# A change to a kernel

A Trainium2 kernel in Tile for eight cores. Each change is traced through the code before it is run; then its result is given, and at the end why.

## The inputs

From the reference program:

~~~python
D_MODEL = 1024
BATCH = 1
SEQ = 1024
DEPTH = 1
RET_HEADS = 4
RET_DK = 256
RET_DV = 512
RET_CHUNK = 128
RET_QK_W = RET_HEADS * RET_DK
RET_V_W = RET_HEADS * RET_DV
ATT_GROUPS = ((128, 1), (512, 4), (2048, 16))
N_ATT_GROUPS = len(ATT_GROUPS)
ATT_HEADS_PER_GROUP = 4
ATT_HEAD_DIM = 128
ATT_GROUP_W = ATT_HEADS_PER_GROUP * ATT_HEAD_DIM
N_ATT_HEADS = N_ATT_GROUPS * ATT_HEADS_PER_GROUP
REL_BUCKETS = 32
REL_MAX_DIST = 2048
D_FF = 4 * D_MODEL
N_BRANCHES = 2
RMS_EPS = 1e-6
GN_EPS = 1e-5
ROPE_BASE = 10000.0
IN_SIZES = ([RET_QK_W, RET_QK_W, RET_V_W, RET_V_W]
            + [ATT_GROUP_W] * (3 * N_ATT_GROUPS)
            + [D_MODEL] * N_BRANCHES)
IN_COLS = sum(IN_SIZES)
IN_OFFSETS = [sum(IN_SIZES[:i + 1]) for i in range(len(IN_SIZES) - 1)]
kernel_name = "hybrid_retention_dilated_attn_block"
_drawn_inputs = setup_float32
def setup_float32(seed: int = 0) -> dict:
    key = jax.random.key(0)
    ks = jax.random.split(key, 18)
    nrm = jax.random.normal
    f32 = jnp.float32
    return {
        "x": nrm(ks[0], (BATCH, SEQ, D_MODEL), f32),
        "c": nrm(ks[1], (BATCH, D_MODEL), f32),
        "w_ada": nrm(ks[2], (DEPTH, D_MODEL, 6 * D_MODEL), f32) * D_MODEL ** -0.5,
        "b_ada": nrm(ks[3], (DEPTH, 6 * D_MODEL), f32) * 0.02,
        "norm1_g": 1.0 + 0.02 * nrm(ks[4], (DEPTH, D_MODEL), f32),
        "w_in": nrm(ks[5], (DEPTH, D_MODEL, IN_COLS), f32) * D_MODEL ** -0.5,
        "rel_bias": nrm(ks[6], (REL_BUCKETS, N_ATT_HEADS), f32) * 0.5,
        "ret_gn_g": 1.0 + 0.02 * nrm(ks[7], (DEPTH, RET_V_W), f32),
        "ret_gn_b": 0.02 * nrm(ks[8], (DEPTH, RET_V_W), f32),
        "w_ret_out": nrm(ks[9], (DEPTH, RET_V_W, D_MODEL), f32) * RET_V_W ** -0.5,
        "w_att_out": nrm(ks[10], (DEPTH, ATT_GROUP_W, D_MODEL), f32) * ATT_GROUP_W ** -0.5,
        "w_o": nrm(ks[11], (DEPTH, D_MODEL, D_MODEL), f32) * D_MODEL ** -0.5,
        "norm2_g": 1.0 + 0.02 * nrm(ks[12], (DEPTH, D_MODEL), f32),
        "w_ff1": nrm(ks[13], (DEPTH, D_MODEL, D_FF), f32) * D_MODEL ** -0.5,
        "w_ff2": nrm(ks[14], (DEPTH, D_FF, D_MODEL), f32) * D_FF ** -0.5,
        "norm_f_g": 1.0 + 0.02 * nrm(ks[15], (D_MODEL,), f32),
    }
def setup_float32(seed=0):
    import zlib
    import numpy as np
    out = dict(_drawn_inputs(seed))
    spreads = {}
    factors = {'norm1_g': 5.291,
     'ret_gn_g': 21.418,
     'ret_gn_b': 21.525,
     'norm2_g': 13.749,
     'norm_f_g': 21.063,
     'rel_bias': 14.762}
    for name, (base, spread) in spreads.items():
        noise = np.random.default_rng([zlib.crc32(name.encode()), seed]).standard_normal(out[name].shape)
        drawn = base * np.exp(spread * noise) if base else spread * noise
        out[name] = __import__('jax').numpy.asarray(drawn.astype(out[name].dtype))
    for name, factor in factors.items():
        out[name] = (out[name] * factor).astype(out[name].dtype)
    return out
def setup_inputs():
    return {k: jnp.asarray(v).astype(jnp.bfloat16) for k, v in setup_float32(0).items()}
~~~

## The kernel

This version passes the check below. Parts that the changes do not touch are left out, as marked.

~~~python
import contextlib
import math
import numpy as np
import ml_dtypes
from concourse import mybir, bass
from concourse.libnrt import PhysicalAddress, get_dma_mask_from_physical, logical_to_physical_core_id
BF = mybir.dt.bfloat16
F32 = mybir.dt.float32
AF = mybir.ActivationFunctionType
ALU = mybir.AluOpType
AX = mybir.AxisListType
G8 = [list(range(8))]
NEG = -1e30
POOL = mybir.EngineType.Pool
MANUAL = True
def input_shard_spec():
    return {
        "w_ff1": (None, None, "hbm"),
        "w_ff2": (None, "hbm", None),
    }
def _bucket(dist):
    d = np.maximum(dist, 1).astype(np.float32)
    large = 16 + (np.log(d / np.float32(16)) / np.float32(math.log(2048 / 16)) * np.float32(16)).astype(np.int32)
    large = np.minimum(large, 31)
    return np.where(dist < 16, dist, large)
R1N, R2N = 1152, 384
def _consts():
    bf = ml_dtypes.bfloat16
    oh = np.zeros((33, R1N + 2 * R2N), np.float32)
    def fill(col, bucket_dist, valid):
        if valid:
            oh[int(_bucket(np.array([bucket_dist]))[0]), col] = 1.0
        else:
            oh[32, col] = NEG
    for y in range(R1N):
        m = 639 - y
        fill(y, m, 0 <= m <= 128)
    for y in range(R2N):
        m = 255 - y
        fill(R1N + y, m * 4, 0 <= m <= 128)
        fill(R1N + R2N + y, (m // 4) * 16, m >= 0 and m % 4 == 0 and m // 4 <= 128)
    ident = np.eye(128, dtype=np.float32)
    J = ident[::-1]
    caus = (np.arange(128)[None, :] >= np.arange(128)[:, None]).astype(np.float32)
    cst = np.concatenate([ident, J, caus, np.ones((128, 128), np.float32)], axis=1)
    rot = np.zeros((8, 128, 4, 512), np.float32)
    flag = np.zeros((8, 128, 1), np.float32)
# ... lines 48 to 50 left out
    for r in range(8):
        p, h = r % 2, r // 2
        lg = np.log1p(-(2.0 ** (-5.0 - h)))
        ang = (np.float32(1) * (p * 512 + i).astype(np.float32))[None, :] * inv.astype(np.float32)[:, None]
        c, s = np.cos(ang.astype(np.float64)), np.sin(ang.astype(np.float64))
        qd, kd = np.exp(lg * (i - 256)), np.exp(lg * (256 - i)) / 16.0
        rot[r, :, 0], rot[r, :, 1] = c * qd, s * qd
        rot[r, :, 2], rot[r, :, 3] = c * kd, s * kd
        flag[r] = math.exp(lg * 512) if p else 0.0
        hm[r] = 0.0 if p else NEG
    return oh.astype(bf), cst.astype(bf), rot.astype(bf), np.concatenate([flag, hm], axis=2)
def _target(arm, tr):
    lg = int(arm.logical)
    ph = logical_to_physical_core_id(lg - lg % 8 + tr, arm.node_id_4, trn_type="TRN2")
    return PhysicalAddress.from_phys(ph), get_dma_mask_from_physical(arm.pa.phys, ph)
def _mask0(r):
    ph = [logical_to_physical_core_id(i, 0, trn_type="TRN2") for i in (r, 0)]
    return get_dma_mask_from_physical(*ph)
def kernel(tc, ins, outs):
    nc = tc.nc
    PE, DV, AC, GP, SY = nc.tensor, nc.vector, nc.scalar, nc.gpsimd, nc.sync
    pid = nc.partition_id()
    p_ = pid % 2
    h_ = pid // 2
    x = ins["x"][0]
    w_in = ins["w_in"][0].rearrange("(k p) c -> p k c", p=128)
    w_ada = ins["w_ada"][0].rearrange("(k p) c -> p k c", p=128)
    oh_d, cst_d, rot_d, fh_d = [nc.inline_tensor(a, name=n) for a, n in zip(_consts(), ["c_oh", "c_cst", "c_rot", "c_fh"])]
    rscr = nc.dram_tensor("rscr", (1, R1N + 2 * R2N), BF)
    with contextlib.ExitStack() as es:
        P = es.enter_context(tc.sbuf_pool(name="keep", bufs=1))
        pmm = es.enter_context(tc.psum_pool(name="pmm", bufs=5))
        ph1 = contextlib.ExitStack()
        psx_cm = contextlib.ExitStack()
        psx = psx_cm.enter_context(tc.psum_pool(name="psx", bufs=1))
        sb = ph1.enter_context(tc.sbuf_pool(name="ph1", bufs=1))
        if MANUAL:
            es.enter_context(tc.manual_schedule())
        def mm():
            return pmm.tile([128, 512], F32, name="mm", tag="mm")
        def tr(n=512):
            return pmm.tile([128, n], BF, name="tr", tag="mm")
        hist = []
        def load(out, in_, depth=4):
            i = SY.dma_start(out=out, in_=in_)
            i = getattr(i, "ins", i)
            if len(hist) >= depth:
                tc.add_manual_dep(i, hist[len(hist) - depth].name, mybir.DependencyInfo(mybir.DependencyClass.Sync, mybir.DependencyReason.DATA), reason="queue depth")
            hist.append(i)
        crow = sb.tile([1, 1024], BF, name="crow")
        AC.dma_start(out=crow[:], in_=ins["c"][:, :])
        xh = sb.tile([128, 4, 1024], BF, name="xh", tag="xh")
        wad1 = sb.tile([128, 8, 256], BF, name="wad1", tag="wad1")
        for i in range(2):
            SY.dma_start(out=xh[:, 2 * i:2 * i + 2, :], in_=x[bass.ds(p_ * 512 + i * 256, 256), :].rearrange("(b p) c -> p b c", p=128))
            if i == 0:
                SY.dma_start(out=wad1[:], in_=w_ada[:, :, bass.ds(pid * 256, 256)])
        cst = P.tile([128, 512], BF, name="cst")
        vrow = sb.tile([56, 128], BF, name="vrow")
        AC.dma_start(out=cst[:], in_=cst_d[:, :])
        AC.dma_start(out=vrow[0:48, :], in_=ins["b_ada"][0].rearrange("(k p) -> k p", p=128))
        AC.dma_start(out=vrow[48:56, :], in_=ins["norm1_g"][0].rearrange("(k p) -> k p", p=128))
        ident, J, caus, ones = cst[:, 0:128], cst[:, 128:256], cst[:, 256:384], cst[:, 384:512]
        vrow2 = sb.tile([24, 128], BF, name="vrow2")
        fh = P.tile([128, 2], F32, name="fh")
        flag, hm = fh[:, 0:1], fh[:, 1:2]
        oh = sb.tile([33, R1N + 2 * R2N], BF, name="oh", tag="oh")
        rb = sb.tile([33, 3], BF, name="rb")
        DV.memset(rb[:], 1.0)
        def small_loads(n):
            if n == 0:
                SY.dma_start(out=oh[:], in_=oh_d[:, :])
                SY.dma_start(out=rb[0:32, :].unsqueeze(2), in_=ins["rel_bias"].rearrange("b (g h) -> b g h", g=3)[:, :, bass.ds(h_, 1)])
                return
            SY.dma_start(out=fh[:], in_=fh_d[bass.ds(pid, 1)].rearrange("o p a -> (o p) a"))
            for r0, ap, n in ((0, ins["norm2_g"][0], 8), (8, ins["ret_gn_g"][0, bass.ds(h_ * 512, 512)], 4),
                              (12, ins["ret_gn_b"][0, bass.ds(h_ * 512, 512)], 4), (16, ins["norm_f_g"][:], 8)):
                SY.dma_start(out=vrow2[r0:r0 + n, :], in_=ap.rearrange("(k p) -> k p", p=128))
        mhalf = P.tile([128, 2], F32, name="mhalf")
        DV.memset(mhalf[:], -0.5)
        one1 = P.tile([1, 1], BF, name="one1")
        DV.memset(one1[:], 1.0)
        wt = P.tile([128, 512], BF, name="wt")
        DV.memset(wt[:], 0.25)
        warm = P.tile([128, 1], F32, name="warm")
        AC.activation(warm[:], mhalf[:, 0:1], AF.Tanh)
        watt = P.tile([128, 8, 9, 128], BF, name="watt", tag="RA")
        wret = P.tile([128, 8, 1536], BF, name="wret", tag="RB")
        ATT0 = 6144
        order = [(1, 1), (2, 1), (0, 1), (1, 2), (2, 2), (0, 2), (0, 0), (1, 0), (2, 0)]
        slot = {gp: n for n, gp in enumerate(order)}
        def load_att(gp):
            g, part = gp
            load(watt[:, :, slot[gp], :], w_in[:, :, bass.ds(h_ * 128 + (ATT0 + (3 * g + part) * 512), 128)])
        cps = mm()
        for k in range(8):
            PE.matmul(cps[:, k:k + 1], crow[:, k * 128:(k + 1) * 128], one1[:], start=True, stop=True)
        th = sb.tile([128, 8], F32, name="th")
        AC.activation(th[:], cps[:, 0:8], AF.Tanh, scale=0.5)
        sc = P.tile([128, 8], BF, name="sc")
        DV.scalar_tensor_tensor(sc[:], th[:], 1.0, cps[:, 0:8], ALU.add, ALU.mult)
        def keep_warm(n, cols=512):
            m = psx.tile([128, 1536], F32, name="S", tag="S")
            for _ in range(n):
                PE.matmul(m[:, 0:cols], wt[:, 0:128], wt[:, 0:cols], start=True, stop=True)
        keep_warm(10)
        vc = P.tile([128, 56], F32, name="vc")
        vc2 = P.tile([128, 24], F32, name="vc2")
        def modulation_mm(w, ntile, name):
            m = mm()
            for j in range(ntile):
                for k in range(8):
                    PE.matmul(m[:, j:j + 1], w[:, k, j * 128:(j + 1) * 128], sc[:, k:k + 1], start=(k == 0), stop=(k == 7))
            mine = P.tile([128, ntile], F32, name="modmine" + name)
            def out():
                i = DV.tensor_scalar(mine[:], m[:, 0:ntile], 0.5, None, ALU.mult)
                return getattr(i, "ins", i)
            return mine, out
        def modulation_gather(mine, dst, stream):
            with tc.collective(replica_groups=G8, shared_outs=[dst], sems=1, stream=stream) as cc:
                inc = cc.remote_dma_broadcast_einops(dst, mine[:], remote_sem=cc.sems[0], repeat="R p f -> S p R f")
                cc.wait_inc(cc.sems[0], inc, acquire=[dst])
        sqt = [P.tile([128, 1024], BF, name="sq%d" % i) for i in range(2)]
        ssx = sb.tile([128, 4], F32, name="ssx")
        rsx = sb.tile([128, 4], F32, name="rsx")
        def x_sq(i):
            AC.activation(sqt[0][:], xh[:, 2 * i, :], AF.Square, scale=1.0 / 32, accum_out=ssx[:, 2 * i:2 * i + 1])
            DV.scalar_tensor_tensor(sqt[1][:], xh[:, 2 * i + 1, :], 1.0 / 1024, xh[:, 2 * i + 1, :], ALU.mult, ALU.mult, accum_out=ssx[:, 2 * i + 1:2 * i + 2])
            GP.tensor_scalar(ssx[:, 2 * i:2 * i + 2], ssx[:, 2 * i:2 * i + 2], 1e-6, None, ALU.add)
            GP.tensor_tensor(rsx[:, 2 * i:2 * i + 2], ssx[:, 2 * i:2 * i + 2], mhalf[:, 0:2], ALU.pow)
        def x_scale(b, eng):
            if eng == "v":
                DV.tensor_scalar(xh[:, b, :], xh[:, b, :], rsx[:, b:b + 1], None, ALU.mult)
            else:
                AC.mul(xh[:, b, :], xh[:, b, :], rsx[:, b:b + 1])
        mod1 = P.tile([128, 8, 2], F32, name="mod1")
        with tc.collective(replica_groups=G8, shared_outs=[mod1[:]], sems=1, stream="m1") as cc:
            x_sq(0)
            mine, gate = modulation_mm(wad1, 2, "m1")
            hist += [gate()] * 4
            inc = cc.remote_dma_broadcast_einops(mod1[:], mine[:], remote_sem=cc.sems[0], repeat="R p f -> S p R f")
            x_scale(0, "v")
            x_scale(1, "v")
            x_sq(1)
            cc.wait_inc(cc.sems[0], inc, acquire=[mod1[:]])
        load_att(order[0])
        load_att(order[1])
        vps = tr(56)
        PE.transpose(vps[:], vrow[:], ident[0:56, 0:56])
        AC.copy(vc[:], vps[:])
        hT = sb.tile([128, 8, 512], BF, name="hT")
        m1b = P.tile([128, 16], F32, name="m1b")
        A1 = P.tile([128, 8], F32, name="A1")
        B1 = m1b
        def affine(eng, out, in_, a, b):
            if eng == "v":
                DV.tensor_scalar(out, in_, a, b, ALU.mult, ALU.add)
            else:
                AC.activation(out, in_, AF.Identity, scale=a, bias=b)
        korder = (0, 4, 1, 5, 2, 6, 3, 7)
        def x_T(i):
            ts = [tr(1024), tr(1024)]
            for b in range(2):
                for k in korder:
                    PE.transpose(ts[k // 4][:, (k % 4) * 256 + b * 128:(k % 4) * 256 + (b + 1) * 128], xh[:, 2 * i + b, k * 128:(k + 1) * 128], ident)
            return ts
        def x_affine(i, ts):
            for k in korder:
                affine("va"[k // 4], hT[:, k, i * 256:(i + 1) * 256], ts[k // 4][:, (k % 4) * 256:(k % 4 + 1) * 256], A1[:, k:k + 1], B1[:, k:k + 1])
        def k_half(g, i, m):
            for n, k in enumerate(korder):
                PE.matmul(m[:, i * 256:(i + 1) * 256], watt[:, k, slot[(g, 1)], :], hT[:, k, i * 256:(i + 1) * 256], start=(n == 0), stop=(n == 7))
        ts0 = x_T(0)
        keep_warm(4)
        DV.tensor_tensor(m1b[:], mod1[:].rearrange("p r f -> p (r f)"), vc[:, 0:16], ALU.add)
        DV.scalar_tensor_tensor(A1[:], m1b[:, 8:16], 1.0, vc[:, 48:56], ALU.add, ALU.mult)
        x_affine(0, ts0)
        mk = [mm()]
        k_half(1, 0, mk[0])
        x_scale(2, "v")
        x_scale(3, "v")
        ts1 = x_T(1)
        x_affine(1, ts1)
        mk.append(mm())
        k_half(2, 0, mk[1])
        for gp in order[2:5]:
            load_att(gp)
        small_loads(0)
        load_att(order[5])
        small_loads(1)
        for gp in order[6:9]:
            load_att(gp)
        xo = P.tile([128, 1024], BF, name="xo")
        for q in range(2):
            load(xo[64 * q:64 * q + 64, :], x[bass.ds(pid * 64 + 512 * q, 64), :])
        load(wret[:, :, 256:512], w_in[:, :, bass.ds(h_ * 256 + 1024, 256)])
        rot = sb.tile([128, 4, 512], BF, name="rot")
        load(rot[:], rot_d[bass.ds(pid, 1)].rearrange("o p a b -> (o p) a b"))
        rrow = sb.tile([1, R1N + 2 * R2N], BF, name="rrow", tag="rrow")
        def bias_rows():
            rps = psx.tile([128, 1536], F32, name="S", tag="S")
            for (c0, n) in ((0, 512), (512, 512), (1024, 128)):
                PE.matmul(rps[0:1, c0:c0 + n], rb[:, 0:1], oh[:, c0:c0 + n], start=True, stop=True)
            DV.tensor_copy(rrow[:, 0:1152], rps[0:1, 0:1152])
            for g in (1, 2):
                c0 = R1N + (g - 1) * R2N
                rps2 = mm()
                PE.matmul(rps2[0:1, 0:R2N], rb[:, g:g + 1], oh[:, c0:c0 + R2N], start=True, stop=True)
                AC.copy(rrow[:, c0:c0 + R2N], rps2[0:1, 0:R2N])
            SY.dma_start(out=rscr[:, :], in_=rrow[:])
        M1 = sb.tile([128, 4, 640], BF, name="M1")
        M23 = sb.tile([128, 2, 256], BF, name="M23")
        rs = rscr[:, :]
        def overlap(off, pstep, n):
            return bass.AP(tensor=rs.tensor, offset=off, ap=[[pstep, 128], [1, n]])
        def bias_tiles():
            for g in range(2):
                SY.dma_start(out=M23[:, g, :], in_=overlap(R1N + g * R2N, 1, 256))
            for r in range(4):
                SY.dma_start(out=M1[:, r, :], in_=overlap(3 - r, 4, 640))
            DV.tensor_scalar(M1[:, :, 0:128], M1[:, :, 0:128], hm, None, ALU.add)
            DV.tensor_scalar(M23[:, :, 0:128], M23[:, :, 0:128], hm, None, ALU.add)
        def proj_T(w, hh, n=512):
            m = mm()
            for k in range(8):
                PE.matmul(m[:, 0:n], w(k), hh[:, k, :], start=(k == 0), stop=(k == 7))
            return m
        evn = [0]
        def evac(out, in_, scale=None, eng=None):
            evn[0] += 1
            if eng is None:
                eng = "v" if evn[0] % 2 else "a"
            if eng == "v":
                if scale is None:
                    DV.tensor_copy(out, in_)
                else:
                    DV.tensor_scalar(out, in_, scale, None, ALU.mult)
            else:
                if scale is None:
                    AC.copy(out, in_)
                else:
                    AC.mul(out, in_, scale)
        kvsend = sb.tile([128, 2304], BF, name="kvsend")
        kvrecv = sb.tile([128, 2304], BF, name="kvrecv")
        k1own = sb.tile([128, 512], BF, name="k1own")
        v1own = sb.tile([128, 4, 128], BF, name="v1own")
        for j, (g, dst) in enumerate(((1, kvsend[:, 0:512]), (2, kvsend[:, 512:1024]), (0, k1own[:]))):
            if j < 2:
                k_half(g, 1, mk[j])
            else:
                mk.append(mm())
                for n, k in enumerate(korder):
                    PE.matmul(mk[2][:], watt[:, k, slot[(g, 1)], :], hT[:, k, :], start=(n == 0), stop=(n == 7))
            evac(dst, mk[j][:], eng="vav"[j])
        evac(kvsend[:, 2048:2176], k1own[:, 384:512])
        hTv = hT[:].rearrange("p k (l r) -> p k r l", r=4)
        for r in range(4):
            m = mm()
            for k in range(8):
                PE.matmul(m[:, 0:256], hTv[:, k, r, :], watt[:, k, 3:5, :].rearrange("p a b -> p (a b)"), start=(k == 0), stop=(k == 7))
            evac(kvsend[:, 1024 + r * 256:1024 + (r + 1) * 256], m[:, 0:256])
            if r == 1:
                bias_rows()
                t = tr(24)
                PE.transpose(t[:], vrow2[:], ident[0:24, 0:24])
                DV.tensor_copy(vc2[:], t[:])
        for b in (3, 0, 1, 2):
            m = mm()
            for k in range(8):
                PE.matmul(m[:, 0:128], hT[:, k, b * 128:(b + 1) * 128], watt[:, k, 5, :], start=(k == 0), stop=(k == 7))
            evac(v1own[:, b, :], m[:, 0:128])
            if b == 3:
                evac(kvsend[:, 2176:2304], v1own[:, 3, :])
        def exchange(dst, src, stream):
            with tc.collective(replica_groups=G8, shared_outs=[dst], sems=1, stream=stream) as cc:
                for arm in tc.SwitchCoreId([POOL], n=256):
                    pa, mask = _target(arm, (int(arm.logical) % 8) ^ 1)
                    cc.remote_dma(dst, src, remote_sem=cc.sems[0], pid=pa.pnc, routing_id=pa.rid, dma_engine_mask=mask)
                    cc.wait_inc(cc.sems[0], bin(mask).count("1"), acquire=[dst])
        exchange(kvrecv[:], kvsend[:], "kv")
        for n in range(2):
            load(wret[:, :, 512 + 256 * n:768 + 256 * n], w_in[:, :, bass.ds(h_ * 512 + 2048 + 256 * n, 256)])
            if n == 0:
                bias_tiles()
                load(wret[:, :, 0:256], w_in[:, :, bass.ds(h_ * 256, 256)])
        for n in range(2):
            load(wret[:, :, 1024 + 256 * n:1280 + 256 * n], w_in[:, :, bass.ds(h_ * 512 + 4096 + 256 * n, 256)])
        wad2 = sb.tile([128, 8, 512], BF, name="wad2", tag="xh")
        for n in range(2):
            load(wad2[:, :, 256 * n:256 * n + 256], w_ada[:, :, bass.ds(pid * 512 + 2048 + 256 * n, 256)])
        wg = P.tile([128, 8, 2048], BF, name="wg", tag="R1")
        for n in range(8):
            load(wg[:, :, n * 256:(n + 1) * 256], w_in[:, :, 10752 + n * 256:10752 + (n + 1) * 256])
        wao = P.tile([128, 4, 1024], BF, name="wao")
        for n in range(2):
            load(wao[:, :, 512 * n:512 * n + 512], ins["w_att_out"][0].rearrange("(k p) c -> p k c", p=128)[:, :, 512 * n:512 * n + 512])
        aq = sb.tile([128, 3, 512], BF, name="aq", tag="rrow")
        for g in range(3):
            m = proj_T(lambda k, g=g: watt[:, k, slot[(g, 0)], :], hT)
            evac(aq[:, g, :], m[:, ::-1], 128 ** -0.5)
        ysend = sb.tile([128, 8, 5, 64], BF, name="ysend")
        yrecv = P.tile([128, 8, 5, 64], BF, name="yrecv")
        ySa = ysend[:, :, 4, :].rearrange("p s (l r) -> p s l r", r=4)
        es_, dens, pTs = {}, {}, {}
        def att_scores(r):
            S = psx.tile([128, 1536], F32, name="S", tag="S")
            q = [aq[:, g, :].rearrange("p (l r) -> p r l", r=4)[:, 3 - r, :] for g in range(3)]
            def kk(buf, g):
                return buf[:, (g - 1) * 512:g * 512].rearrange("p (l r) -> p r l", r=4)[:, r, :]
# ... lines 360 to 366 left out
            nm = sb.tile([128, 2], F32, name="nm", tag="nm", bufs=2)
            DV.tensor_tensor_reduce(S[:, 0:640], S[:, 0:640], M1[:, r, :], -1.0, 3e38, ALU.add, ALU.min, nm[:, 0:1])
            DV.tensor_tensor_reduce(S[:, 640:1152], S[:, 640:1152], M23[:].rearrange("p a b -> p (a b)"), -1.0, nm[:, 0:1], ALU.add, ALU.min, nm[:, 1:2])
            e = sb.tile([128, 1152], BF, name="e", tag="e", bufs=2)
            den = sb.tile([128, 1], F32, name="den", tag="den", bufs=2)
            AC.activation(e[:], S[:, 0:1152], AF.Exp, scale=-1.0, bias=nm[:, 1:2], accum_out=den[:])
            es_[r], dens[r] = e, den
        band = ((0, 32), (0, 64), (32, 96), (64, 128), (96, 128))
        boff = (0, 32, 96, 160, 224)
        def att_norm(r):
            e, den = es_[r], dens[r]
            DV.reciprocal(den[:], den[:])
            DV.tensor_scalar(e[:], e[:], den[:], None, ALU.mult)
        def att_T(r):
            e = es_[r]
            pT = sb.tile([128, 768], BF, name="pT", tag="pT", bufs=2)
            t = tr(512)
            for c in range(4):
                PE.transpose(t[:, c * 128:(c + 1) * 128], e[:, 640 + c * 128:768 + c * 128], J)
            evac(pT[:, 0:512], t[:], eng="v")
            t = tr(256)
            for c, (l0, l1) in enumerate(band):
                PE.matmul(t[:, boff[c]:boff[c] + l1 - l0], e[:, c * 128:(c + 1) * 128], J[:, l0:l1], is_transpose=True)
            evac(pT[:, 512:768], t[:], eng="a")
            pTs[r] = pT
        def att_AV(r):
            o, pT = mm(), pTs[r]
            for c in range(4):
                b_, g = (kvrecv, kvsend)[c % 2], c // 2
                v = b_[:, 1024 + r * 256 + g * 128:1024 + r * 256 + (g + 1) * 128]
                PE.matmul(o[:, 0:128], v, pT[:, c * 128:(c + 1) * 128], start=(c == 0), stop=False)
            for c, (l0, l1) in enumerate(band):
                v = v1own[:, c - 1, :] if c else kvrecv[:, 2176:2304]
                PE.matmul(o[:, l0:l1], v, pT[:, 512 + boff[c]:512 + boff[c] + l1 - l0], start=False, stop=(c == 4))
            DV.tensor_copy(ySa[:, :, :, r], o[:, 0:128].rearrange("p (s l) -> p s l", s=8))
        def rotary_mm(w0):
            a = []
            for t in range(2):
                m = proj_T(lambda k, t=t: wret[:, k, w0 + t * 128:w0 + (t + 1) * 128], hT)
                s = sb.tile([128, 512], BF, name="rt", tag="rt", bufs=4)
                AC.copy(s[:], m[:])
                a.append(s)
            return a
        def rotary_mul(a, out, ci, o):
            c, s = rot[:, ci, :], rot[:, ci + 1, :]
            u, v, op = ((c, s, ALU.subtract), (s, c, ALU.add))[o]
            t1 = sb.tile([128, 512], BF, name="rt1", tag="rt1", bufs=2)
            t2 = sb.tile([128, 512], BF, name="rt2", tag="rt2", bufs=2)
            DV.tensor_tensor(t1[:], a[0][:], u, ALU.mult)
            DV.tensor_tensor(t2[:], a[1][:], v, ALU.mult)
            DV.tensor_tensor(out[:, o, :], t1[:], t2[:], op)
        rkT = sb.tile([128, 2, 512], BF, name="rkT")
        rqT = sb.tile([128, 2, 512], BF, name="rqT")
        rv = sb.tile([128, 4, 512], BF, name="rv")
        rkn = sb.tile([128, 4, 256], BF, name="rkn")
        stsend = sb.tile([128, 2, 512], BF, name="stsend")
        strecv = sb.tile([128, 2, 512], BF, name="strecv")
        st0 = sb.tile([128, 2, 512], BF, name="st0")
        sgg = sb.tile([128, 4, 512], BF, name="sgg", tag="oh")
        sgb = sb.tile([128, 4, 512], BF, name="sgb", tag="wad1")
        def ret_v(b):
            m = mm()
            for k in range(8):
                PE.matmul(m[:], hT[:, k, b * 128:(b + 1) * 128], wret[:, k, 512:1024], start=(k == 0), stop=(k == 7))
            evac(rv[:, b, :], m[:])
        def ret_kT():
            for b2 in range(2):
                t = tr(512)
                for b in (2 * b2, 2 * b2 + 1):
                    for d in range(2):
                        PE.transpose(t[:, (b % 2) * 256 + d * 128:(b % 2) * 256 + (d + 1) * 128], rkT[:, d, b * 128:(b + 1) * 128], ident)
                evac(rkn[:, 2 * b2:2 * b2 + 2, :].rearrange("p a b -> p (a b)"), t[:])
        def ret_state():
            for d in range(2):
                m = mm()
                for b in range(4):
                    PE.matmul(m[:], rkn[:, b, d * 128:(d + 1) * 128], rv[:, b, :], start=(b == 0), stop=(b == 3))
                evac(stsend[:, d, :], m[:])
        gt = {}
        def ret_g_tanh(t4):
            m = gm0[t4] = proj_T(lambda k: wret[:, k, 1024 + t4 * 128:1024 + (t4 + 1) * 128], hT)
            gt[t4] = sb.tile([128, 512], BF, name="tt", tag="tt", bufs=2)
            def act():
                AC.activation(gt[t4][:], m[:], AF.Tanh, scale=0.5)
            return act
        def ret_g_post(t4):
            sg = sb.tile([128, 512], BF, name="sg", tag="sg", bufs=2)
            DV.scalar_tensor_tensor(sg[:], gt[t4][:], 1.0, gm0[t4][:], ALU.add, ALU.mult)
            DV.tensor_scalar(sgg[:, t4, :], sg[:], gnh[:, t4:t4 + 1], None, ALU.mult)
            DV.tensor_scalar(sgb[:, t4, :], sg[:], gnh[:, 4 + t4:5 + t4], None, ALU.mult)
        gm0 = {}
        sT = {}
        def ret_scores(jb):
            m = mm()
            n = 512 - 128 * jb
            for d in range(2):
                PE.matmul(m[:, 0:n], rkT[:, d, jb * 128:(jb + 1) * 128], rqT[:, d, jb * 128:512], start=(d == 0), stop=(d == 1))
            s = sb.tile([128, n], BF, name="sT%d" % jb)
            DV.tensor_tensor(s[:, 0:128], m[:, 0:128], caus, ALU.mult)
            if n > 128:
                AC.copy(s[:, 128:n], m[:, 128:n])
            sT[jb] = s
        gnh = P.tile([128, 8], F32, name="gnh")
        outs_, rons = {}, {}
        def ret_out(ib):
            m = pm3.tile([128, 512], F32, name="ro", tag="ro") if ib else mm()
# ... lines 473 to 477 left out
            st = sb.tile([128, 6], F32, name="bst", tag="bst", bufs=2)
            DV.bn_stats(st[:], m[:])
            mv = sb.tile([128, 2], F32, name="mv", tag="mv", bufs=2)
            DV.bn_aggr(mv[:], st[:])
            rs_ = sb.tile([128, 4], F32, name="rs_", tag="rs_", bufs=2)
            GP.tensor_scalar(rs_[:, 1:2], mv[:, 1:2], 1e-5, None, ALU.add)
            GP.tensor_tensor(rs_[:, 0:1], rs_[:, 1:2], mhalf[:, 0:1], ALU.pow)
            GP.tensor_scalar(rs_[:, 2:3], mv[:, 0:1], -1.0, None, ALU.mult)
            GP.tensor_tensor(rs_[:, 3:4], rs_[:, 2:3], rs_[:, 0:1], ALU.mult)
            outs_[ib] = (m, rs_)
        def ret_norm(ib):
            m, rs_ = outs_[ib]
            ron = sb.tile([128, 512], BF, name="ron", tag="ron", bufs=2)
            AC.activation(ron[:], m[:], AF.Identity, scale=rs_[:, 0:1], bias=rs_[:, 3:4])
            rons[ib] = ron
        def ret_fin(ib, ron):
            t = tr(512)
            for d in range(4):
                PE.transpose(t[:, d * 128:(d + 1) * 128], ron[:, d * 128:(d + 1) * 128], ident)
            cs = slice(ib * 128, (ib + 1) * 128)
            yt = sb.tile([128, 4, 128], BF, name="yt", tag="yt", bufs=2)
            DV.tensor_tensor(yt[:], t[:].rearrange("p (d i) -> p d i", d=4), sgg[:, :, cs], ALU.mult)
            DV.tensor_tensor(ysend[:, 2 * ib:2 * ib + 2, 0:4, :].rearrange("p s d i -> p d s i"), yt[:].rearrange("p d (s i) -> p d s i", s=2),
                             sgb[:, :, cs].rearrange("p d (s i) -> p d s i", s=2), ALU.add)
        DV.tensor_scalar(gnh[:], vc2[:, 8:16], 0.5, None, ALU.mult)
        sso = P.tile([128, 2], F32, name="sso")
        xon = sqt[1]
        hoT = P.tile([128, 8, 128], BF, name="hoT")
        xoT = P.tile([128, 8, 128], BF, name="xoT")
        def own_T(src, q):
            t = tr(512)
            for j in range(4):
                k = 4 * q + j
                PE.transpose(t[:, j * 128:(j + 1) * 128], src[:, k * 128:(k + 1) * 128], ident)
            return t
        AC.activation(sqt[0][:], xo[:], AF.Square, accum_out=sso[:, 0:1])
        DV.tensor_scalar(sso[:, 0:1], sso[:, 0:1], 1.0 / 1024, 1e-6, ALU.mult, ALU.add)
        GP.tensor_tensor(sso[:, 1:2], sso[:, 0:1], mhalf[:, 0:1], ALU.pow)
        DV.tensor_scalar(xon[:], xo[:], sso[:, 1:2], None, ALU.mult)
        def own_norm():
            for q in range(2):
                t = own_T(xon, q)
                for j in range(4):
                    k = 4 * q + j
                    affine("va"[q], hoT[:, k, :], t[:, j * 128:(j + 1) * 128], A1[:, k:k + 1], B1[:, k:k + 1])
        a = rotary_mm(256)
        att_scores(0)
# ... lines 525 to 550 left out
        mod2 = P.tile([128, 8, 4], F32, name="mod2")
        mine2, m2out = modulation_mm(wad2, 4, "m2")
        att_norm(2)
        att_T(2)
# ... lines 555 to 562 left out
        pm3 = pm3_cm.enter_context(tc.psum_pool(name="pm3", bufs=3, reuse_waits="tile"))
        DV.tensor_scalar(st0[:], strecv[:], flag, None, ALU.mult)
        ret_g_post(1)
        t2 = ret_g_tanh(2)
# ... lines 567 to 582 left out
        tg = P.tile([128, 16, 128], BF, name="tg")
        gm = {}
        def gates(q, half):
            if half == 0:
                gm[q] = mm()
            m = gm[q]
            for j in range(2 * half, 2 * half + 2):
                ct = 4 * q + j
                for k in range(8):
                    PE.matmul(m[:, j * 128:(j + 1) * 128], wg[:, k, ct * 128:(ct + 1) * 128], hoT[:, k, :], start=(k == 0), stop=(k == 7))
            if half == 1:
                AC.activation(tg[:, 4 * q:4 * q + 4, :].rearrange("p a b -> p (a b)"), m[:], AF.Tanh, scale=0.5)
        ret_norm(2)
        ret_fin(1, rons[1])
# ... lines 597 to 601 left out
        ret_fin(3, rons[3])
        with tc.collective(replica_groups=G8, shared_outs=[yrecv[:]], sems=1, stream="y") as cc:
            inc = cc.remote_dma_broadcast_einops(yrecv[:].rearrange("p r t a -> p r (t a)"), ysend[:].rearrange("p s t a -> p s (t a)"), remote_sem=cc.sems[0], rearrange="R p S f -> S p R f")
            cc.wait_inc(cc.sems[0], inc, acquire=[yrecv[:]])
        modulation_gather(mine2, mod2[:], "m2")
        gates(1, 1)
        for q in range(2):
            t = own_T(xo, q)
            evac(xoT[:, 4 * q:4 * q + 4, :].rearrange("p a b -> p (a b)"), t[:], eng="va"[q])
        for q in (2, 3):
            gates(q, 0)
            gates(q, 1)
        identf = P.tile([64, 64], F32, name="identf")
        DV.tensor_copy(identf[:], ident[0:64, 0:64])
        onesf = P.tile([64, 128], F32, name="onesf")
        DV.memset(onesf[:], 1.0)
        epsc = P.tile([128, 1], F32, name="epsc")
        DV.memset(epsc[:], 1e-6)
        AC.activation(warm[:], epsc[:], AF.Sqrt)
        m2b = P.tile([128, 32], F32, name="m2b")
        A2 = P.tile([128, 8], F32, name="A2")
        g1h = P.tile([128, 8], F32, name="g1h")
        B2, g2, gf = m2b[:, 8:16], m2b[:, 24:32], vc2[:, 16:24]
        def mod2_use():
            DV.tensor_tensor(m2b[:], mod2[:].rearrange("p r f -> p (r f)"), vc[:, 16:48], ALU.add)
            DV.tensor_scalar(g1h[:], m2b[:, 0:8], 0.5, None, ALU.mult)
            DV.scalar_tensor_tensor(A2[:], m2b[:, 16:24], 1.0, vc2[:, 0:8], ALU.add, ALU.mult)
        pm3_cm.close()
        ph1.close()
        sb = es.enter_context(tc.sbuf_pool(name="ph2", bufs=1, reuse_waits="tile"))
# ... lines 632 to 634 left out
        wro = [P.tile([128, 16, 512], BF, name="wro%d" % n, tag=t) for n, t in enumerate(("RA", "RB"))]
# ... lines 636 to 638 left out
        wo = sb.tile([128, 8, 1024], BF, name="wo")
        for n in range(4):
            load(wo[:, :, 256 * n:256 * n + 256], ins["w_o"][0].rearrange("(k p) c -> p k c", p=128)[:, :, 256 * n:256 * n + 256])
        wf1 = sb.tile([128, 8, 2048], BF, name="wf1")
        for n in range(8):
            load(wf1[:, :, n * 256:(n + 1) * 256], ins["w_ff1"][0].rearrange("(k p) c -> p k c", p=128)[:, :, n * 256:(n + 1) * 256])
        wf2 = P.tile([128, 16, 1024], BF, name="wf2", tag="R1")
# ... lines 646 to 648 left out
        def flat(t, c0, c1):
            return t[:, c0:c1, :].rearrange("p a b -> p (a b)")
        yr = yrecv[:]
        mg = sb.tile([128, 8, 128], BF, name="mg")
        W = [slice(0, 64), slice(64, 128)]
        x1T = sb.tile([128, 8, 128], F32, name="x1T")
        h2T = sb.tile([128, 8, 128], BF, name="h2T")
        y1 = sb.tile([128, 8, 128], BF, name="y1")
        u2s = {}
        def rstd(ss_ps, name):
            n = ss_ps.shape[0]
            r = sb.tile([n, 2], F32, name="rw" + name)
            AC.activation(r[:, 0:1], ss_ps, AF.Sqrt, scale=1.0 / 1024, bias=epsc[0:n, :])
            DV.reciprocal(r[:, 1:2], r[:, 0:1])
            return r[:, 1:2]
        def att_proj(w):
            m = mm()
            for ct in range(8):
                for h in range(4):
                    PE.matmul(m[:, ct * 64:(ct + 1) * 64], wao[:, h, ct * 128:(ct + 1) * 128], yr[:, 2 * h + w, 4, :], start=(h == 0), stop=(h == 3))
            u2 = sb.tile([128, 8, 64], BF, name="u2", tag="u2", bufs=2)
            DV.scalar_tensor_tensor(u2[:], tg[:, 8:16, W[w]], 1.0, m[:].rearrange("p (c a) -> p c a", c=8), ALU.add, ALU.mult)
            u2s[w] = u2
        def ret_proj(w, hook={}):
            for c4 in range(2):
# ... lines 674 to 684 left out
                u1 = sb.tile([128, 4, 64], BF, name="u1", tag="u1", bufs=2)
                DV.scalar_tensor_tensor(u1[:], tg[:, cs, W[w]], 1.0, m[:, 0:256].rearrange("p (c a) -> p c a", c=4), ALU.add, ALU.mult)
                DV.tensor_tensor(mg[:, cs, W[w]], u1[:], u2s[w][:, cs, :], ALU.add)
        def w_o(w, hook={}):
            sq = sb.tile([128, 8, 64], BF, name="sqw", tag="sqw", bufs=2)
# ... lines 690 to 704 left out
        def sumsq(sq, ps, cts=range(8)):
            for ct in cts:
                PE.matmul(ps, sq[:, ct, :], ones[:, 0:1], start=(ct == 0), stop=(ct == 7))
        rps = {}
        dgs = {}
        def diag(w, r):
            dgs[w] = sb.tile([64, 64], F32, name="dg%d" % w)
            DV.tensor_scalar(dgs[w][:], identf[:], r, None, ALU.mult)
        def bcast(w):
            rps[w] = pmm.tile([128, 64], F32, name="rp", tag="mm")
            PE.matmul(rps[w][:], onesf[:], dgs[w][:], start=True, stop=True)
        def h2(w):
            for n in range(2):
                ks = slice(4 * n, 4 * n + 4)
                tn = sb.tile([128, 4, 64], BF, name="tn", tag="tn", bufs=2)
                DV.tensor_tensor(tn[:], y1[:, ks, W[w]], rps[w][:].unsqueeze(1).broadcast_to([128, 4, 64]), ALU.mult)
                DV.tensor_tensor(h2T[:, ks, W[w]], tn[:], B2[:, ks].unsqueeze(2).broadcast_to([128, 4, 64]), ALU.add)
        sps = psu.tile([128, 512], F32, name="sps", tag="sps")
        uo = sb.tile([128, 16, 128], BF, name="uo")
        um = sb.tile([128, 16, 128], BF, name="um")
        def ff1(hh, u, cols, q, hook={}, per=None):
# ... lines 726 to 734 left out
            rl = sb.tile([128, per, n], BF, name="rl", tag="rl", bufs=2)
# ... lines 736 to 743 left out
        def norm_a():
            sumsq(sqA, ss[0])
            diag(0, rstd(ss[0], "a"))
        ret_proj(1, {2: norm_a, 3.5: lambda: (bcast(0), h2(0))})
        sqB = []
        def norm_b():
            sumsq(sqB[0], ss[1])
            diag(1, rstd(ss[1], "b"))
# ... lines 752 to 755 left out
        h2m = sb.tile([128, 8, 128], BF, name="h2m")
# ... lines 757 to 761 left out
        fsend = sb.tile([128, 8, 128], BF, name="fsend")
        frecv = sb.tile([128, 8, 128], BF, name="frecv")
# ... lines 764 to 777 left out
        F = [slice(0, 80), slice(80, 128)]
        HC = [slice(640, 1024), slice(0, 320), slice(320, 640)]
        orecv = [P.tile([F[i].stop - F[i].start, 8, 1024], BF, name="orecv%d" % i, tag=t) for i, t in enumerate(("RA", "RB"))]
        prow = psu.tile([128, 512], F32, name="sps", tag="sps")
        fin_state = []
        def ff2_own(w, hook={}):
            n = F[w].stop - F[w].start
            x2 = sb.tile([128, 8, n], BF, name="x2%d" % w)
            xg = sb.tile([128, 8, n], BF, name="xg%d" % w)
            sq = sb.tile([128, 8, n], BF, name="sqf%d" % w)
            to = [pm2.tile([128, 640], BF, name="to", tag="to") for _ in range(2)]
            ps = prow[0:n, w:w + 1]
            def fin(*cts):
                sumsq(sq, ps, cts)
                for ct in cts:
                    PE.transpose(to[ct // 5][0:n, (ct % 5) * 128:(ct % 5 + 1) * 128], xg[:, ct, :], ident)
# ... lines 794 to 813 left out
        def finish(w, to, ps):
            n = F[w].stop - F[w].start
            r = rstd(ps, "f%d" % w)
            os_ = sb.tile([n, 1024], BF, name="osend%d" % w)
            DV.tensor_scalar(os_[:, 0:640], to[0][0:n, :], r, None, ALU.mult)
            AC.mul(os_[:, 640:1024], to[1][0:n, 0:384], r)
            return os_
        total = sum(bin(_mask0(r)).count("1") for r in range(1, 8))
        with tc.collective(replica_groups=G8, shared_outs=[o[:] for o in orecv], sems=6, stream="out") as cc:
            def send(w, os_):
                for arm in tc.SwitchCoreId([POOL], n=256):
                    rk = int(arm.logical) % 8
                    pa, mask = _target(arm, 0)
                    if rk:
                        for n, cs in enumerate(HC):
                            cc.remote_dma(orecv[w][:, rk, cs], os_[:, cs], remote_sem=cc.sems[3 * w + n], pid=pa.pnc, routing_id=pa.rid, dma_engine_mask=mask)
                    else:
                        if w == 0:
                            cc.wait_entry_barrier(synchronizes=[orecv[0][:], orecv[1][:]])
                        for n in range(3):
                            cc.wait_inc(cc.sems[3 * w + n], total, acquire=[orecv[w][:, 1:, HC[n]]])
            toA, psA, finA = ff2_own(0)
            osA = []
            def wave_a():
                finA(*range(8))
                osA.append(finish(0, toA, psA))
                send(0, osA[0])
# ... lines 841 to 857 left out
~~~

## The check

Each version is built for the chip and then run in the instruction-level simulator with its race detector on. The run must end, and the outputs must be finite and agree with the reference within bounds. A version can fail by a data race, a semaphore race, a deadlock, NaN or inf, wrong values, a read of memory that it has not written, or a refusal by the build. The simulator fills memory that was never written with NaN and refuses most reads of bytes that still belong to an earlier tile. Tile gives a tile its slot at its first write; tiles of one tag take their slots in the order in which the code first writes them, while other ready work may be reordered; a deadlock over slots is found when the kernel is built. The race detector takes semaphore waits and drains, with what follows from them, as order. Queue order serves between TensorE's matmuls and transposes, except in the row-tile case below; on another engine it does not order a compute instruction's write after an earlier compute instruction's read, whatever the distance. It also counts as data races, when nothing orders them, two engines on one PSUM bank and 32-partition quadrant, reads included; two matmuls from different row tiles of one tiling mode into one bank and quadrant; and two Pool instructions in which different Q7 cores both read or both write the same 16 partitions, the cores being counted from each operand's start partition. A wait on an engine's compute instruction covers its earlier compute instructions. Most reads of SBUF or PSUM bytes last written under another tensor's name are refused, padding included.

## Change 1, to the kernel above

~~~diff
--- before.py
+++ after.py
@@ -101,13 +101,15 @@
         AC.dma_start(out=crow[:], in_=ins["c"][:, :])
         xh = sb.tile([128, 4, 1024], BF, name="xh", tag="xh")
         wad1 = sb.tile([128, 8, 256], BF, name="wad1", tag="wad1")
-        for i in range(2):
-            SY.dma_start(out=xh[:, 2 * i:2 * i + 2, :], in_=x[bass.ds(p_ * 512 + i * 256, 256), :].rearrange("(b p) c -> p b c", p=128))
-            if i == 0:
-                SY.dma_start(out=wad1[:], in_=w_ada[:, :, bass.ds(pid * 256, 256)])
+        def load_x(b, n):
+            SY.dma_start(out=xh[:, b:b + n, :], in_=x[bass.ds(p_ * 512 + b * 128, n * 128), :].rearrange("(b p) c -> p b c", p=128))
+        load_x(0, 2)
+        SY.dma_start(out=wad1[:], in_=w_ada[:, :, bass.ds(pid * 256, 256)])
+        load_x(2, 1)
+        load_x(3, 1)
         cst = P.tile([128, 512], BF, name="cst")
         vrow = sb.tile([56, 128], BF, name="vrow")
-        AC.dma_start(out=cst[:], in_=cst_d[:, :])
+        AC.dma_start(out=cst[:, 0:128], in_=cst_d[:, 0:128])
         AC.dma_start(out=vrow[0:48, :], in_=ins["b_ada"][0].rearrange("(k p) -> k p", p=128))
         AC.dma_start(out=vrow[48:56, :], in_=ins["norm1_g"][0].rearrange("(k p) -> k p", p=128))
         ident, J, caus, ones = cst[:, 0:128], cst[:, 128:256], cst[:, 256:384], cst[:, 384:512]
@@ -120,6 +122,7 @@
         def small_loads(n):
             if n == 0:
                 SY.dma_start(out=oh[:], in_=oh_d[:, :])
+                SY.dma_start(out=cst[:, 128:512], in_=cst_d[:, 128:512])
                 SY.dma_start(out=rb[0:32, :].unsqueeze(2), in_=ins["rel_bias"].rearrange("b (g h) -> b g h", g=3)[:, :, bass.ds(h_, 1)])
                 return
             SY.dma_start(out=fh[:], in_=fh_d[bass.ds(pid, 1)].rearrange("o p a -> (o p) a"))
@@ -153,7 +156,7 @@
             m = psx.tile([128, 1536], F32, name="S", tag="S")
             for _ in range(n):
                 PE.matmul(m[:, 0:cols], wt[:, 0:128], wt[:, 0:cols], start=True, stop=True)
-        keep_warm(10)
+        keep_warm(9)
         vc = P.tile([128, 56], F32, name="vc")
         vc2 = P.tile([128, 24], F32, name="vc2")
         def modulation_mm(w, ntile, name):
@@ -171,33 +174,20 @@
                 inc = cc.remote_dma_broadcast_einops(dst, mine[:], remote_sem=cc.sems[0], repeat="R p f -> S p R f")
                 cc.wait_inc(cc.sems[0], inc, acquire=[dst])
         sqt = [P.tile([128, 1024], BF, name="sq%d" % i) for i in range(2)]
-        ssx = sb.tile([128, 4], F32, name="ssx")
+        ssx = sb.tile([128, 5], F32, name="ssx")
         rsx = sb.tile([128, 4], F32, name="rsx")
-        def x_sq(i):
-            AC.activation(sqt[0][:], xh[:, 2 * i, :], AF.Square, scale=1.0 / 32, accum_out=ssx[:, 2 * i:2 * i + 1])
-            DV.scalar_tensor_tensor(sqt[1][:], xh[:, 2 * i + 1, :], 1.0 / 1024, xh[:, 2 * i + 1, :], ALU.mult, ALU.mult, accum_out=ssx[:, 2 * i + 1:2 * i + 2])
-            GP.tensor_scalar(ssx[:, 2 * i:2 * i + 2], ssx[:, 2 * i:2 * i + 2], 1e-6, None, ALU.add)
-            GP.tensor_tensor(rsx[:, 2 * i:2 * i + 2], ssx[:, 2 * i:2 * i + 2], mhalf[:, 0:2], ALU.pow)
-        def x_scale(b, eng):
-            if eng == "v":
-                DV.tensor_scalar(xh[:, b, :], xh[:, b, :], rsx[:, b:b + 1], None, ALU.mult)
+        def x_sq(b, eng, cs=slice(0, 1024), col=None):
+            col = b if col is None else col
+            acc = ssx[:, col:col + 1]
+            if eng == "a":
+                AC.activation(sqt[0][:, cs], xh[:, b, cs], AF.Square, scale=1.0 / 32, accum_out=acc)
             else:
-                AC.mul(xh[:, b, :], xh[:, b, :], rsx[:, b:b + 1])
-        mod1 = P.tile([128, 8, 2], F32, name="mod1")
-        with tc.collective(replica_groups=G8, shared_outs=[mod1[:]], sems=1, stream="m1") as cc:
-            x_sq(0)
-            mine, gate = modulation_mm(wad1, 2, "m1")
-            hist += [gate()] * 4
-            inc = cc.remote_dma_broadcast_einops(mod1[:], mine[:], remote_sem=cc.sems[0], repeat="R p f -> S p R f")
-            x_scale(0, "v")
-            x_scale(1, "v")
-            x_sq(1)
-            cc.wait_inc(cc.sems[0], inc, acquire=[mod1[:]])
-        load_att(order[0])
-        load_att(order[1])
-        vps = tr(56)
-        PE.transpose(vps[:], vrow[:], ident[0:56, 0:56])
-        AC.copy(vc[:], vps[:])
+                DV.scalar_tensor_tensor(sqt[1][:, cs], xh[:, b, cs], 1.0 / 1024, xh[:, b, cs], ALU.mult, ALU.mult, accum_out=acc)
+        def x_rs(b0, b1):
+            GP.tensor_scalar(ssx[:, b0:b1], ssx[:, b0:b1], 1e-6, None, ALU.add)
+            GP.tensor_tensor(rsx[:, b0:b1], ssx[:, b0:b1], mhalf[:, 0:b1 - b0], ALU.pow)
+        def x_scale(b):
+            DV.tensor_scalar(xh[:, b, :], xh[:, b, :], rsx[:, b:b + 1], None, ALU.mult)
         hT = sb.tile([128, 8, 512], BF, name="hT")
         m1b = P.tile([128, 16], F32, name="m1b")
         A1 = P.tile([128, 8], F32, name="A1")
@@ -207,28 +197,53 @@
                 DV.tensor_scalar(out, in_, a, b, ALU.mult, ALU.add)
             else:
                 AC.activation(out, in_, AF.Identity, scale=a, bias=b)
-        korder = (0, 4, 1, 5, 2, 6, 3, 7)
+        korder = (0, 4, 1, 2, 5, 3, 6, 7)
+        kslot = {k: (k // 4, k % 4) for k in range(8)}
         def x_T(i):
-            ts = [tr(1024), tr(1024)]
+            ts = [pmm.tile([128, 4, 256], BF, name="tx", tag="mm"), pmm.tile([128, 4, 256], BF, name="tx", tag="mm")]
             for b in range(2):
                 for k in korder:
-                    PE.transpose(ts[k // 4][:, (k % 4) * 256 + b * 128:(k % 4) * 256 + (b + 1) * 128], xh[:, 2 * i + b, k * 128:(k + 1) * 128], ident)
+                    t, n = kslot[k]
+                    PE.transpose(ts[t][:, n, b * 128:(b + 1) * 128], xh[:, 2 * i + b, k * 128:(k + 1) * 128], ident)
             return ts
         def x_affine(i, ts):
             for k in korder:
-                affine("va"[k // 4], hT[:, k, i * 256:(i + 1) * 256], ts[k // 4][:, (k % 4) * 256:(k % 4 + 1) * 256], A1[:, k:k + 1], B1[:, k:k + 1])
+                t, n = kslot[k]
+                affine("va"[t], hT[:, k, i * 256:(i + 1) * 256], ts[t][:, n, :], A1[:, k:k + 1], B1[:, k:k + 1])
         def k_half(g, i, m):
             for n, k in enumerate(korder):
                 PE.matmul(m[:, i * 256:(i + 1) * 256], watt[:, k, slot[(g, 1)], :], hT[:, k, i * 256:(i + 1) * 256], start=(n == 0), stop=(n == 7))
+        mod1 = P.tile([128, 8, 2], F32, name="mod1")
+        load_att(order[0])
+        with tc.collective(replica_groups=G8, shared_outs=[mod1[:]], sems=1, stream="m1") as cc:
+            x_sq(0, "a")
+            x_sq(1, "v")
+            x_rs(0, 2)
+            mine, gate = modulation_mm(wad1, 2, "m1")
+            hist += [gate()] * 4
+            inc = cc.remote_dma_broadcast_einops(mod1[:], mine[:], remote_sem=cc.sems[0], repeat="R p f -> S p R f")
+            x_scale(0)
+            x_scale(1)
+            x_sq(2, "a")
+            x_sq(3, "a", slice(0, 512))
+            x_sq(3, "v", slice(512, 1024), 4)
+            cc.wait_inc(cc.sems[0], inc, acquire=[mod1[:]])
+        load_att(order[1])
+        x_rs(2, 3)
+        GP.tensor_tensor(ssx[:, 3:4], ssx[:, 3:4], ssx[:, 4:5], ALU.add)
+        x_rs(3, 4)
+        vps = tr(56)
+        PE.transpose(vps[:], vrow[:], ident[0:56, 0:56])
+        DV.tensor_copy(vc[:], vps[:])
         ts0 = x_T(0)
-        keep_warm(4)
+        keep_warm(2)
         DV.tensor_tensor(m1b[:], mod1[:].rearrange("p r f -> p (r f)"), vc[:, 0:16], ALU.add)
         DV.scalar_tensor_tensor(A1[:], m1b[:, 8:16], 1.0, vc[:, 48:56], ALU.add, ALU.mult)
         x_affine(0, ts0)
         mk = [mm()]
         k_half(1, 0, mk[0])
-        x_scale(2, "v")
-        x_scale(3, "v")
+        x_scale(2)
+        x_scale(3)
         ts1 = x_T(1)
         x_affine(1, ts1)
         mk.append(mm())
~~~

### Trace

1. Hunks in order.
 - `load_x`: four SY DMAs; `xh` blocks 2 and 3 arrive separately.
 - `cst`: AC loads columns 0:128, and SY loads 128:512 in `small_loads(0)`.
 - `keep_warm` 10→9 and 4→2: tag "S".
 - `ssx` 4→5 columns; `x_sq` per block with a column slice; `x_rs` on GP; `x_scale` without `eng`.
 - `korder` reordered; `kslot`; `x_T` tiles are now [128,4,256] on tag "mm".
 - `load_att(order[0])` before the collective, which alters `hist`.
 - `x_rs` for blocks 2 and 3 after `cc.wait_inc`; `vc` copied by DV instead of AC.

2. Does `load_x` cover `xh` once, in bounds? `load_x(0,2)` reads rows p_*512+0..255, `load_x(2,1)` +256..383, `load_x(3,1)` +384..511. The top is 512+511=1023 of 1024. `out=xh[:, b:b + n, :]` is [128,n,1024], which matches `(b p) c -> p b c` at n=2 and n=1. The old pair covered the same rows, so every block has its writer.

3. Does anything read `J`, `caus` or `ones` before the new SY DMA into `cst[:, 128:512]`? `small_loads(0)` stands after `k_half(2, 0, mk[1])`. Before it the printed code reads only `ident` (columns 0:128) for `vps` and in `x_T`; `keep_warm` uses `wt`. `J` is first read in `att_T`, `caus` in `ret_scores`, `ones` in `sumsq`; all are called later. The two DMAs together write 128+384=512 columns under one name, so Tile sees the true writer of each. The destination is disjoint from `ident`, and even a wait on whole-tile readers would not close a loop: the transposes depend on `xh`, ahead in the SY queue, and on `rsx`.

4. Sums of squares, by hand. `x_sq(0,"a")` fills column 0 and `x_sq(1,"v")` column 1; `x_rs(0, 2)` adds 1e-6 and raises to -0.5 with `mhalf[:, 0:2]`. Block 2 goes to column 2, with `x_rs(2, 3)` using `mhalf[:, 0:1]`, shape [128,1]. Block 3: AC squares columns 0:512 with scale 1/32 (squared, 1/1024) into column 3; DV does 512:1024 with factor 1/1024 into column 4. GP then executes `ssx[:, 3:4]` += `ssx[:, 4:5]`, and only afterwards does `x_rs(3, 4)` add eps, once. The mean is the same up to rounding. Column 4 is written before its read, and five columns hold index 4.

5. Are those GP operations legal and ordered? All operands are SBUF, start at partition 0 and have matching [128,1] shapes, so each Q7 core touches only its own 16 partitions. The Trainium skill states that consecutive Pool instructions are a hazard where a different core's partitions are read; that is not the case here. The AC and DV writes to `ssx` and the in-place chain are visible tile accesses, for which Tile emits the semaphores. Scratch: `sqt[0][:, 0:512]` is rewritten by AC after the block-2 square, and `sqt[1][:, 512:1024]` by DV; each scratch keeps one writing engine here, with declared overlaps.

6. Does block scaling overtake its square? `x_scale(2)` and `x_scale(3)` write `xh` blocks 2 and 3 and read `rsx` columns 2 and 3. Those columns derive from all three partial sums, so the AC and DV reads of `xh` finish first. The two half reads touch disjoint columns of block 3. No access is left loose.

7. Can moving `x_rs` past `cc.wait_inc` hang? GP order, if the wait sits on Pool, is `x_rs(0,2)`, broadcast, wait, `x_rs(2,3)`, add, `x_rs(3,4)`. The broadcast needs `mine`, written by `gate()` on DV. DV order: `x_sq(1,"v")`, gate, `x_scale(0)`, `x_scale(1)`, the half square of block 3. None of these needs an operation after the wait: scales 0 and 1 need only `x_rs(0,2)`. Every core therefore sends before it waits. Afterwards DV copies `vc`, then reads `mod1`, which needed the wait anyway; `x_scale(2)` comes later still. No cycle appears.

8. `hist`. `load_att(order[0])` runs with an empty list: no dependency, and L0 is appended. Then `hist += [gate()] * 4` gives [L0,g,g,g,g]. `order[1]`: length 5, index 1, g. `order[2]` takes index 2 (g), `order[3]` index 3 (g), `order[4]` index 4 (g), `order[5]` index 5, which is L1. Each named instruction was issued earlier in the code. The gate needs `wad1`, queued on SY before L0, so SY blocking at `order[1]` does not starve it. `order[0]` fills slot 0 for `(1,1)`, the weights of `k_half(1, 0, ...)`. `watt` is still the first user of tag "RA".

9. PSUM tiles and slots. A [128,4,256] BF tile is 2048 bytes per partition, one bank like `mm()`. `kslot[k]` is (k//4, k%4): k=0 gives (0,0), k=5 gives (1,1), k=7 gives (1,3); bytes n*512+b*256 equal the old offsets. First writes on tag "mm" run cps, mod, vps, ts0 pair (five slots), then `mk[0]`, ts1 pair, `mk[1]`. `mk[0]` needs cps, read by AC and DV early; the ts1 pair needs mod (gate) and vps, whose DV copy precedes all affine work; `mk[1]` needs a ts0 tile, freed by `x_affine(0)`. None waits on its own successor.

10. Banks and order. Tile t is still read by one engine, `"va"[t]`: DV on `ts[0]`, AC on `ts[1]`, after PE wrote them, with same-bank pairs serialized by Tile. `korder` (0,4,1,2,5,3,6,7) is a permutation of eight, so start at n==0 and stop at n==7 still bracket each sum. The half-1 start clears the bank's written bits per the Trainium skill, but half 0 is already complete and its data stay.

11. Is the DV copy `DV.tensor_copy(vc[:], vps[:])` legal? It reads BF from PSUM at element alignment and writes F32 to SBUF. Its `vrow` source is complete (0:48 and 48:56), and `ident[0:56, 0:56]` lies in the AC-loaded part. The remaining printed callers of `x_sq` and `x_scale` use the new signatures.

12. The deciding lines are printed; the elided parts of `att_scores` and others come after the `cst` load. The riskiest new access is the late fill of `J`, `caus` and `ones`, closed by `small_loads(0)` standing before every printed use. Next is the fifth `ssx` column, closed by the GP add placed before `x_rs(3, 4)`. With no fault left standing, the version is expected to pass.

Verdict before the run: it passes the check (chance of passing: 90 in 100).

### Result

The version passed the check.

## Why change 1 passed

A near version read memory that it had not written, or went out of bounds:

~~~text
concourse.bass_interp.WorkerFailure: Worker process crashed during simulation: 2 (exit code 1), 3 (exit code 1), 4 (exit code 1), 5 (exit code 1), 6 (exit code 1), 7 (exit code 1), 8 (exit code 1)
Worker 2 raised RuntimeError: Attempt to read data for sbuf tensor watt_141 (id: 19) accessed memory that's uninitialized
(The other workers' errors are in this exception's `raised`, and on stderr.)
~~~

From that version to this one:

~~~diff
--- before.py
+++ after.py
@@ -229,4 +229,5 @@
             x_sq(3, "v", slice(512, 1024), 4)
             cc.wait_inc(cc.sems[0], inc, acquire=[mod1[:]])
+        load_att(order[1])
         x_rs(2, 3)
         GP.tensor_tensor(ssx[:, 3:4], ssx[:, 3:4], ssx[:, 4:5], ALU.add)
@@ -248,5 +249,5 @@
         mk.append(mm())
         k_half(2, 0, mk[1])
-        for gp in order[1:5]:
+        for gp in order[2:5]:
             load_att(gp)
         small_loads(0)
~~~

The easiest place to break was the order of the weight loads around the `x_affine` and `k_half` code. `order` is `[(1, 1), (2, 1), (0, 1), ...]`, so `slot[(2, 1)]` is 1, and `k_half(2, 0, mk[1])` reads `watt[:, k, slot[(g, 1)], :]`, slot 1. Its only writer is `load_att(order[1])`, which this version places right after `cc.wait_inc(...)`, ahead of that matmul in the code. `load_att(order[0])`, before the collective, fills slot 0 for `k_half(1, 0, mk[0])` in the same way.

The near version dropped that line and loaded with `for gp in order[1:5]`, after `k_half(2, 0, mk[1])`. Tile takes dependencies from the order in which the code makes accesses, so a load written after its reader can only be held behind it; nothing holds the reader for the load. The message names `watt_141` as uninitialized. It does not name the instruction; it is the read by `k_half(2, 0, mk[1])`, since in the near version slot 1 has no writer before that read, and slot 1 is the only slot whose load the two hunks move. The rule follows from the code order and the message.

The late `cst[:, 128:512]` load stands before every printed read of `J`, `caus` and `ones`. Behaviour on a chip: not run.

The trace in hindsight. The forecast was right. The trace reached it by closing the other risks, but step 8 checked `load_att(order[1])` only as a `hist` entry: it matched slot 0 to `k_half(1, 0, ...)` and did not match slot 1 to `k_half(2, 0, mk[1])`, the read that the near version broke. Step 12 ranked the `cst` fill as riskiest and left this one out. Recounted: `hist` indices 1, 2, 3, 4 give the gate and index 5 gives the `order[1]` load; the nine "mm" tiles over five buffers agree. Step 1 miscounts: `load_x` issues three SY DMAs, and the fourth in that hunk loads `wad1`. Step 5 gives every GP operand the shape [128,1], but those of `x_rs(0, 2)` are [128,2], which match as well. Neither slip bears on the verdict. Step 7 allowed for a wait on Pool; by default `cc.wait_inc` executes nothing, so that doubt falls away. The pass settles the step 9 slot cycle at the build, and step 3's read order in the simulator only.

To carry over. When weight loads are moved among matmuls in Tile code, match each slot read to the load that fills it, and check that the load stands earlier in the code; checking queue depth does not show this.
